# A change to a kernel

A Trainium2 kernel in Tile. Each change is traced through the code before it is run; then its result is given, and at the end why.

## The inputs

From the reference program:

~~~python
D_MODEL = 1024
BATCH = 1
SEQ = 256
DEPTH = 2
EPS = 1e-6
D_FF = 4 * D_MODEL
CONV_CH = D_MODEL // 2
CONV_WIDTH = 31
ATTN_HEAD_DIM = 64
ATTN_HEADS = (D_MODEL // 2) // ATTN_HEAD_DIM
ATTN_WIDTH = ATTN_HEADS * ATTN_HEAD_DIM
MOBA_BLOCK = 256
MOBA_TOP_K = 3
MOBA_Q_CHUNK = 32
AB_IN_WIDTH = 2 * CONV_CH + 3 * ATTN_WIDTH
AB_OUT_WIDTH = CONV_CH + ATTN_WIDTH
LRU_WIDTH = D_MODEL
LRU_HEADS = 8
LRU_BLOCK = LRU_WIDTH // LRU_HEADS
LRU_CONV_WIDTH = 4
LRU_C = 8.0
N_EVEN = (DEPTH + 1) // 2
N_ODD = DEPTH // 2
kernel_name = "hybrid_conformer_moba_rglru_block"
_drawn_inputs = setup_inputs
def setup_inputs(seed: int = 0) -> dict:
    key = jax.random.key(seed)
    ks = iter(jax.random.split(key, 32))
    f32 = jnp.float32
    def nrm(shape, fan_in):
        return jax.random.normal(next(ks), shape, f32) * (fan_in ** -0.5)
    def gain(shape):
        return 1.0 + 0.02 * jax.random.normal(next(ks), shape, f32)
    def bias(shape):
        return 0.01 * jax.random.normal(next(ks), shape, f32)
    x = jax.random.normal(next(ks), (BATCH, SEQ, D_MODEL), f32)
    a_c = jax.random.uniform(next(ks), (N_ODD, LRU_WIDTH), f32, 0.9, 0.999)
    a_base = a_c ** (1.0 / LRU_C)
    lam = jnp.log(a_base) - jnp.log1p(-a_base)
    return {
        "x": x,
        "mix_norm": gain((DEPTH, D_MODEL)),
        "mlp_norm": gain((DEPTH, D_MODEL)),
        "w_up": nrm((DEPTH, D_MODEL, D_FF), D_MODEL),
        "w_down": nrm((DEPTH, D_FF, D_MODEL), D_FF),
        "ab_w_in": nrm((N_EVEN, D_MODEL, AB_IN_WIDTH), D_MODEL),
        "ab_conv_w": nrm((N_EVEN, CONV_WIDTH, CONV_CH), CONV_WIDTH),
        "ab_ln_g": gain((N_EVEN, CONV_CH)),
        "ab_ln_b": bias((N_EVEN, CONV_CH)),
        "ab_w_out": nrm((N_EVEN, AB_OUT_WIDTH, D_MODEL), AB_OUT_WIDTH),
        "c_w_in": nrm((N_ODD, D_MODEL, 2 * LRU_WIDTH), D_MODEL),
        "c_conv_w": nrm((N_ODD, LRU_CONV_WIDTH, LRU_WIDTH), LRU_CONV_WIDTH),
        "c_conv_b": bias((N_ODD, LRU_WIDTH)),
        "c_w_r": nrm((N_ODD, LRU_HEADS, LRU_BLOCK, LRU_BLOCK), LRU_BLOCK),
        "c_b_r": bias((N_ODD, LRU_HEADS, LRU_BLOCK)),
        "c_w_i": nrm((N_ODD, LRU_HEADS, LRU_BLOCK, LRU_BLOCK), LRU_BLOCK),
        "c_b_i": bias((N_ODD, LRU_HEADS, LRU_BLOCK)),
        "c_lambda": lam,
        "c_w_out": nrm((N_ODD, LRU_WIDTH, D_MODEL), LRU_WIDTH),
        "final_norm": gain((D_MODEL,)),
    }
def setup_inputs(seed=0):
    import zlib
    import numpy as np
    out = dict(_drawn_inputs(seed))
    spreads = {}
    factors = {'mix_norm': 2.85,
     'ab_ln_g': 14.1,
     'ab_ln_b': 27.884,
     'c_conv_b': 23.405,
     'c_b_r': 64.0,
     'c_b_i': 81.824,
     'final_norm': 23.476,
     'mlp_norm': 5.207}
    for name, (base, spread) in spreads.items():
        noise = np.random.default_rng([zlib.crc32(name.encode()), seed]).standard_normal(out[name].shape)
        drawn = base * np.exp(spread * noise) if base else spread * noise
        out[name] = __import__('jax').numpy.asarray(drawn.astype(out[name].dtype))
    for name, factor in factors.items():
        out[name] = (out[name] * factor).astype(out[name].dtype)
    return out
~~~

## The kernel

This version passes the check below.

~~~python
from collections import deque
from contextlib import ExitStack
import concourse.bass as bass
import concourse.tile as tile
from concourse import mybir
from concourse._compat import with_exitstack
from concourse.masks import make_identity
F32 = mybir.dt.float32
F32R = mybir.dt.float32r
AF = mybir.ActivationFunctionType
OP = mybir.AluOpType
P = 128
S = 256
D = 1024
KD = D // P
NF = 4096 // P
CONVW = 31
EPS = 1e-6
BIG = 1e30
NRAW = 4
NSPL = 8
LOOK = 3
WARM = (8, 2, 6)
MLP_SHARE = 1
UNIT = 2620
TAP = 396
@with_exitstack
def hybrid_trunk(ctx, tc, x, mix_norm, mlp_norm, w_up, w_down, ab_w_in, ab_conv_w, ab_ln_g, ab_ln_b,
                 ab_w_out, c_w_in, c_conv_w, c_conv_b, c_w_r, c_b_r, c_w_i, c_b_i, c_lambda,
                 c_w_out, final_norm, out):
    nc = tc.nc
    V, A, G, T = nc.vector, nc.scalar, nc.gpsimd, nc.tensor
    consts = ctx.enter_context(tc.tile_pool(name="consts", bufs=1))
    raws = ctx.enter_context(tc.tile_pool(name="raws", bufs=NRAW))
    spl = ctx.enter_context(tc.tile_pool(name="spl", bufs=NSPL))
    act = ctx.enter_context(tc.tile_pool(name="act", bufs=1))
    work = ctx.enter_context(tc.tile_pool(name="work", bufs=2))
    psum = ctx.enter_context(tc.tile_pool(name="psum", bufs=4, space=bass.MemoryType.PSUM))
    ctx.enter_context(tc.manual_schedule(engines={mybir.EngineType.PE,mybir.EngineType.SP}))
    stages = []
    def open_stage(name):
        e = ExitStack()
        stages.append((e, e.enter_context(tc.tile_pool(name=name, bufs=1, reuse_waits="tile"))))
    def close_stage():
        stages.pop()[0].close()
    def st(tag, shape=(P, S), bufs=1):
        return stages[-1][1].tile(list(shape), F32, name=tag, tag=tag, bufs=bufs)
    def bank(tag):
        return psum.tile([P, 512], F32, name="bank" + tag, tag="bank" + tag)
    def wk(tag, shape=(P, S), dt=F32, bufs=2):
        return work.tile(list(shape), dt, name=tag, tag=tag, bufs=bufs)
    open_stage("conv")
    z = st("z", (P, 4, CONVW - 1 + S))
    y = [st(f"y{c}") for c in range(4)]
    ysum = st("ysum")
    gts = [st(f"gt{i}") for i in range(2)]
    open_stage("start")
    pieces, units = [], []
    raw, WH, WL = {}, {}, {}
    at = {"dma": 0, "split": 0}
    share = [0]
    def piece(kind, ap, n):
        pieces.append((kind, ap, n))
        first = len(units)
        for j in range(n):
            units.append((len(pieces) - 1, j))
        return list(range(first, first + n))
    def cols(w, c0, n):
        return piece("k", w.rearrange("(k p) c -> p k c", p=P)[:, :, c0 * P:(c0 + n) * P], n)
    def rows(ap, n=1):
        return piece("r", ap, n)
    def issue(part=None):
        p = at["dma"]
        if p >= len(pieces):
            return
        kind, ap, n = pieces[p]
        a = ap.shape[1]
        lo, hi = part or (0, a)
        if lo == 0:
            raw[p] = raws.tile([P, 2048], F32, name="raw")
        dst = raw[p][:, :n * 1024].rearrange("p (a b) -> p a b", a=a)
        nc.sync.dma_start(dst[:, lo:hi], ap[:, lo:hi])
        if hi == a:
            at["dma"] = p + 1
    def split_next(parts=2):
        u = at["split"]
        at["split"] = u + 1
        p, j = units[u]
        kind, _, n = pieces[p]
        if kind == "k":
            src = raw[p][:, :n * 1024].rearrange("p (k c) -> p k c", k=KD)[:, :, j * P:(j + 1) * P]
        else:
            src = raw[p][:, j * 1024:(j + 1) * 1024].rearrange("p (k c) -> p k c", k=KD)
        wh = spl.tile([P, KD, P], F32R, name="wh")
        wl = spl.tile([P, KD, P], F32R, name="wl")
        st = KD // parts
        for h in range(parts):
            s = slice(h * st, (h + 1) * st)
            A.activation(wh[:, s], src[:, s], AF.Copy)
            eng = G if share[0] > (u * parts + h) % 4 else V
            eng.tensor_tensor(wl[:, s], src[:, s], wh[:, s].bitcast(F32), op=OP.subtract)
        WH[u], WL[u] = wh, wl
        if j == n - 1:
            issue()
    spent = set()
    def ahead(u, parts=2):
        while at["split"] <= min(u, len(units) - 1):
            if at["split"] >= NSPL and at["split"] - NSPL not in spent:
                return
            split_next(parts)
    def weights(u):
        ahead(u)
        assert u in WH, u
        spent.add(u)
        return WH[u], WL[u]
    w_in = ab_w_in[0]
    u_gate, u_val, u_q, u_k, u_o = {}, {}, {}, {}, {}
    wv = w_in.rearrange("(k p) c -> p k c", p=P)[:, :, 2048:2560]
    for c in (0, 1):
        u_gate[c], = cols(w_in, 4 + c, 1)
        u_val[c], = cols(w_in, c, 1)
    u_q[0], u_q[1] = cols(w_in, 8, 2)
    u_k[0], u_k[1] = cols(w_in, 12, 2)
    for c in (2, 3):
        u_gate[c], = cols(w_in, 4 + c, 1)
        u_val[c], = cols(w_in, c, 1)
        if c == 2:
            u_q[c], = cols(w_in, 8 + c, 1)
            u_k[c], = cols(w_in, 12 + c, 1)
    u_v = rows(wv[:, 0:4], 2) + rows(wv[:, 4:8], 2)
    u_q[3], = cols(w_in, 11, 1)
    u_k[3], = cols(w_in, 15, 1)
    wo = ab_w_out[0].rearrange("(k p) c -> p k c", p=P)
    o_order = [4, 5, 6, 7, 0, 1, 2, 3]
    for i in range(0, 8, 2):
        a = o_order[i]
        u_o[a], u_o[a + 1] = rows(wo[:, a:a + 2], 2)
    def mlp_units(layer):
        up, dn = {}, {}
        wd = w_down[layer].rearrange("(f p) c -> p f c", p=P)
        for f in range(0, NF + 4, 2):
            if f < NF:
                up[f], up[f + 1] = cols(w_up[layer], f, 2)
            if f >= 4:
                dn[f - 4], dn[f - 3] = rows(wd[:, f - 4:f - 2], 2)
        return up, dn
    u_up, u_dn = {}, {}
    u_up[0], u_dn[0] = mlp_units(0)
    u_xr, u_gt, u_co = {}, {}, {}
    for c in range(0, 8, 2):
        u_xr[c], u_xr[c + 1] = cols(c_w_in[0], 8 + c, 2)
        if c == 2:
            u_r, = rows(c_w_r[0].rearrange("h i j -> i h j"))
            u_i, = rows(c_w_i[0].rearrange("h i j -> i h j"))
    for c in range(0, 8, 2):
        u_gt[c], u_gt[c + 1] = cols(c_w_in[0], c, 2)
    wco = c_w_out[0].rearrange("(k p) c -> p k c", p=P)
    for i in range(0, 8, 2):
        u_co[i], u_co[i + 1] = rows(wco[:, i:i + 2], 2)
    u_up[1], u_dn[1] = mlp_units(1)
    prologue = ExitStack()
    prologue.enter_context(tc.manual_schedule())
    xrow = st("xrow", (P, 2, D))
    xsrc = x[0].rearrange("(t p) d -> p t d", p=P)
    nc.sync.dma_start(xrow[:, :, 0:512], xsrc[:, :, 0:512])
    mrow = st("mrow", (16, P))
    R = lambda ap: ap.rearrange("a (b p) -> (a b) p", p=P)
    nc.scalar.dma_start(mrow, R(mix_norm))
    issue((0, 4))
    nc.sync.dma_start(xrow[:, :, 512:1024], xsrc[:, :, 512:1024])
    issue((4, 8))
    issue((0, 4))
    issue((4, 8))
    issue()
    issue()
    ones = consts.tile([P, P], F32, name="ones")
    V.memset(ones, 1.0)
    eps_t = consts.tile([P, 1], F32, name="eps")
    V.memset(eps_t, EPS)
    sqrt_warm = consts.tile([P, 1], F32, name="sqrt_warm")
    A.activation(sqrt_warm, eps_t, AF.Sqrt)
    ident = consts.tile([P, P], F32, name="ident")
    make_identity(nc, ident)
    prow = st("prow", (P, P))
    small = [("mlp", R(mlp_norm), 16), ("lng", R(ab_ln_g), 4),
             ("lnb", R(ab_ln_b), 4), ("cw", R(c_conv_w[0]), 32), ("cb", R(c_conv_b), 8),
             ("br", c_b_r[0], 8), ("bi", c_b_i[0], 8), ("lam", R(c_lambda), 8)]
    col0 = {"mix": 0}
    r0 = 16
    G.memset(prow, 0.0)
    wrow = st("wrow", (P, P))
    G.memset(wrow, 0.0)
    nc.sync.dma_start(wrow[:CONVW * 4, :], R(ab_conv_w[0]))
    for name, ap, n in small:
        nc.sync.dma_start(prow[r0:r0 + n, :], ap)
        col0[name] = r0
        r0 += n
    pcol = consts.tile([P, P], F32, name="pcol")
    wcol = consts.tile([P, P], F32, name="wcol")
    def par(name, c):
        i = col0[name] + c
        return pcol[:, i:i + 1]
    def mm3(dst, wpair, k, xpair, first, last):
        wh, wl = wpair
        xh, xl = xpair
        for n, (a, b) in enumerate(((wh, xh), (wh, xl), (wl, xh))):
            T.matmul(dst, lhsT=a[:, k, :], rhs=b, start=first and n == 0, stop=last and n == 2,
                     skip_group_check=True)
    def project(dst, u, xs, order=range(KD)):
        w = weights(u)
        order = list(order)
        for i, k in enumerate(order):
            mm3(dst, w, k, xs[k], i == 0, i == KD - 1)
    def split_act(src, scale, tag, bufs):
        h = wk(tag + "h", dt=F32R, bufs=bufs)
        lo = wk(tag + "l", dt=F32R, bufs=bufs)
        if scale is None:
            A.activation(h, src, AF.Copy)
            V.tensor_tensor(lo, src, h.bitcast(F32), op=OP.subtract)
        else:
            A.activation(h, src, AF.Copy, scale=scale)
            V.scalar_tensor_tensor(lo, src, scale, h.bitcast(F32), op0=OP.mult, op1=OP.subtract)
        return h, lo
    xT = [act.tile([P, S], F32, name=f"xT{k}") for k in range(KD)]
    rstd = act.tile([P, S], F32, name="rstd")
    ssum = act.tile([P, S], F32, name="ssum")
    sumb = act.tile([P, S], F32, name="sumb")
    def residual_chunk(k, acc, gname, g0, xs):
        V.tensor_tensor(xT[k], acc, xT[k], op=OP.add)
        xs[k] = split_act(xT[k], par(gname, g0 + k), "x", KD)
        if k == 0:
            A.activation(ssum, xT[k], AF.Square)
        elif k == KD - 2:
            A.activation(sumb, xT[k], AF.Square)
        else:
            sq = wk("nsq")
            A.activation(sq, xT[k], AF.Square)
            if k < KD - 2:
                G.tensor_tensor(ssum, ssum, sq, op=OP.add)
            else:
                V.tensor_tensor(sumb, sumb, sq, op=OP.add)
    def finish_norm():
        b = bank("b")
        T.matmul(b[:, :S], lhsT=ones, rhs=ssum, start=True, stop=False)
        T.matmul(b[:, :S], lhsT=ones, rhs=sumb, start=False, stop=True)
        A.activation(rstd, b[:, :S], AF.Sqrt, scale=1.0 / D, bias=eps_t)
        V.reciprocal(rstd, rstd)
    bgq = deque()
    def pump(ns):
        while bgq and ns > 0:
            cost, fn = bgq.popleft()
            fn()
            ns -= cost
    warm = bank("b")
    def keep_warm(n):
        for _ in range(n):
            T.matmul(warm[:, :P], lhsT=ones, rhs=ones, start=True, stop=True)
    keep_warm(WARM[0])
    xs = {}
    xb = {}
    T.transpose(warm[:, :16], mrow, ident[:16, :16])
    V.tensor_copy(pcol[:, :16], warm[:, :16])
    def x_transpose(k):
        xb[k] = bank("a")
        for t in range(2):
            T.transpose(xb[k][:, t * P:(t + 1) * P], xrow[:, t, k * P:(k + 1) * P], ident)
        V.tensor_copy(xT[k], xb[k][:, :S])
    share[0] = 4
    for k in range(4):
        x_transpose(k)
        if k:
            xs[k - 1] = split_act(xT[k - 1], par("mix", k - 1), "x", KD)
        if k == 1:
            split_next(4)
    bg0, bv0 = bank("b"), bank("b")
    wg0, wv0 = weights(u_gate[0]), None
    for k in range(4, KD + 4):
        if k < KD:
            x_transpose(k)
        if k <= KD:
            xs[k - 1] = split_act(xT[k - 1], par("mix", k - 1), "x", KD)
        if k == 4:
            split_next(4)
            wv0 = weights(u_val[0])
        mm3(bg0[:, :S], wg0, k - 4, xs[k - 4], k == 4, k == KD + 3)
        if k >= 6:
            mm3(bv0[:, :S], wv0, k - 6, xs[k - 6], k == 6, False)
    for k in range(6, KD):
        mm3(bv0[:, :S], wv0, k, xs[k], False, k == KD - 1)
    ahead(u_gate[1])
    scr = st("scr", (P, D))
    rcol = act.tile([P, 2], F32, name="rcol")
    for t in range(2):
        V.tensor_tensor_reduce(scr, xrow[:, t, :], xrow[:, t, :], 1.0, 0.0, op0=OP.mult, op1=OP.add,
                               accum_out=rcol[:, t:t + 1])
    A.activation(rcol, rcol, AF.Sqrt, scale=1.0 / D, bias=eps_t)
    V.reciprocal(rcol, rcol)
    diag = st("diag", (P, 2, P))
    for t in range(2):
        V.tensor_scalar(diag[:, t], ident, rcol[:, t:t + 1], None, op0=OP.mult)
    G.memset(z[:, :, :CONVW - 1], 0.0)
    def conv_tap(c, j):
        src = z[:, c, j:j + S]
        w = wcol[:, j * 4 + c:j * 4 + c + 1]
        if j == 0:
            V.tensor_scalar(y[c], src, w, None, op0=OP.mult)
        else:
            V.scalar_tensor_tensor(y[c], src, w, y[c], op0=OP.mult, op1=OP.add)
    def slot(u, emit, tail, dve):
        emit()
        ahead(u + LOOK)
        pump(UNIT - dve)
        tail()
    def add_taps(c):
        for j in range(CONVW):
            bgq.append((TAP, lambda c=c, j=j: conv_tap(c, j)))
            if c and j == 8:
                if c == 1:
                    bgq.append((0, lambda: A.activation(ysum, y[0], AF.Copy)))
                else:
                    bgq.append((0, lambda c=c: G.tensor_tensor(ysum, ysum, y[c - 1], op=OP.add)))
    vgb = {0: (bg0, bv0)}
    def gate_unit(c):
        vgb[c] = (bank("b"), bank("b"))
        project(vgb[c][0][:, :S], u_gate[c], xs)
    def gate_tail(c):
        gt = gts[c % 2]
        V.tensor_tensor(gt, vgb[c][0][:, :S], rstd, op=OP.mult)
        A.activation(gt, gt, AF.Sigmoid)
        G.tensor_tensor(gt, gt, rstd, op=OP.mult)
    def val_unit(c):
        project(vgb[c][1][:, :S], u_val[c], xs)
    def val_tail(c):
        V.tensor_tensor(z[:, c, CONVW - 1:], vgb[c][1][:, :S], gts[c % 2], op=OP.mult)
        add_taps(c)
    def first_tail():
        b = bank("a")
        for t in range(2):
            T.matmul(b[:, t * P:(t + 1) * P], lhsT=ones, rhs=diag[:, t], start=t == 0, stop=True,
                     skip_group_check=True)
        T.transpose(b[:, 256:384], wrow, ident)
        T.transpose(b[:, 384:512], prow, ident)
        V.tensor_copy(rstd, b[:, :S])
        V.tensor_copy(wcol, b[:, 256:384])
        V.tensor_copy(pcol[:, 16:], b[:, 400:512])
        gate_tail(0)
        val_tail(0)
        gate_tail(1)
    slot(u_gate[1], lambda: gate_unit(1), first_tail, 2000)
    close_stage()
    open_stage("attention")
    bias = st("bias", (P, 8, 384))
    dist = st("lg", (P, 384), bufs=2)
    G.iota(dist[:, :P], pattern=[[-1, P]], base=0, channel_multiplier=1,
           allow_small_or_imprecise_dtypes=True)
    G.iota(dist[:, P:], pattern=[[-1, 2 * P]], base=P, channel_multiplier=1,
           allow_small_or_imprecise_dtypes=True)
    for lo in (0, 2 * P):
        G.affine_select(dist[:, lo:lo + P], dist[:, lo:lo + P], pattern=[[-1, P]],
                        compare_op=OP.is_ge, fill=BIG, base=0, channel_multiplier=1)
    def make_bias(hs):
        for h in hs:
            A.activation(bias[:, h, :], dist, AF.Copy, scale=2.0 ** -(h + 1))
    vt = st("vt", (P, 2, 512))
    qT = [st(f"qT{c}") for c in range(4)]
    kT = [st(f"kT{c}") for c in range(4)]
    bv2 = []
    def v_unit(i):
        if i == 0:
            bv2.extend((bank("a"), bank("a")))
        wh, wl = (w.rearrange("p (a b) c -> p a (b c)", a=2) for w in weights(u_v[i]))
        for a in range(2):
            k = 2 * i + a
            xh, xl = xs[k]
            for t in range(2):
                s = slice(t * P, (t + 1) * P)
                for n, (p, q) in enumerate(((xh, wh), (xl, wh), (xh, wl))):
                    T.matmul(bv2[t], lhsT=p[:, s], rhs=q[:, a, :], start=k == 0 and n == 0,
                             stop=k == KD - 1 and n == 2)
    def v_tail():
        for t in range(2):
            A.activation(vt[:, t, :], bv2[t], AF.Copy, scale=rcol[:, t:t + 1])
    qkb = {}
    def qk_slot(u, dst, scale, *tails):
        def emit():
            qkb[u] = bank("b")
            project(qkb[u][:, :S], u, xs)
        def tail():
            V.scalar_tensor_tensor(dst, qkb[u][:, :S], scale, rstd, op0=OP.mult, op1=OP.mult)
            for f, h in tails:
                f(h)
        slot(u, emit, tail, 400 + sum(DVE_COST.get(f.__name__, 0) for f, h in tails))
    pT, oB, pr = {}, {}, {}
    def scores(h):
        c, r = divmod(h, 2)
        r = slice(64 * r, 64 * r + 64)
        b = bank("b")
        T.matmul(b[:, :P], lhsT=qT[c][r, :P], rhs=kT[c][r, :P], start=True, stop=True)
        T.matmul(b[:, P:384], lhsT=qT[c][r, P:], rhs=kT[c][r, :], start=False, stop=True,
                 skip_group_check=True)
        lg = st("lg", (P, 384), bufs=2)
        mn = wk("mn", (P, 2), bufs=4)
        den = wk("den", (P, 2), bufs=4)
        for t, s in enumerate((slice(0, P), slice(P, 384))):
            V.tensor_tensor_reduce(lg[:, s], b[:, s], bias[:, h, s], 1.0, 3.0e38, op0=OP.add, op1=OP.min,
                                   accum_out=mn[:, t:t + 1])
        for t, s in enumerate((slice(0, P), slice(P, 384))):
            A.activation(lg[:, s], lg[:, s], AF.Exp, scale=-1.0, bias=mn[:, t:t + 1],
                         accum_out=den[:, t:t + 1])
        V.reciprocal(den, den)
        for t, s in enumerate((slice(0, P), slice(P, 384))):
            A.activation(lg[:, s], lg[:, s], AF.Copy, scale=den[:, t:t + 1])
        pr[h] = lg
    def probs_t(h):
        b = bank("b")
        for i in range(3):
            T.transpose(b[:, i * P:(i + 1) * P], pr[h][:, i * P:(i + 1) * P], ident)
        t = st("pT", (P, 384), bufs=6)
        A.activation(t, b[:, :384], AF.Copy)
        pT[h] = t
    mx = {}
    def pv(h):
        c, r = divmod(h, 2)
        if r == 0:
            oB[c] = bank("b")
        o = oB[c][64 * r:64 * r + 64]
        vs = slice(64 * h, 64 * h + 64)
        T.matmul(o[:, :S], lhsT=vt[:, 0, vs], rhs=pT[h][:, :S], start=True, stop=False)
        T.matmul(o[:, P:S], lhsT=vt[:, 1, vs], rhs=pT[h][:, S:384], start=False, stop=True)
        if r == 1:
            hh = wk("mh", dt=F32R, bufs=KD)
            ll = wk("ml", dt=F32R, bufs=KD)
            of = st("of", bufs=2)
            A.activation(of, oB[c][:, :S], AF.Copy)
            A.activation(hh, of, AF.Copy)
            V.tensor_tensor(ll, of, hh.bitcast(F32), op=OP.subtract)
            mx[4 + c] = (hh, ll)
    def accumulators():
        t = [bank("a") for _ in range(4)]
        return [t[c // 2][:, (c % 2) * S:(c % 2 + 1) * S] for c in range(KD)]
    def out_rows(accs, u, xp, first):
        w = weights(u)
        for c in range(KD):
            for n, (a, b) in enumerate(((w[0], xp[0]), (w[0], xp[1]), (w[1], xp[0]))):
                T.matmul(accs[c], lhsT=a[:, c, :], rhs=b, start=first and n == 0 and c % 2 == 0,
                         stop=False, skip_group_check=True)
    def out_cols(accs, us, xps, done):
        ws = [weights(u) for u in us]
        for c0 in range(0, KD, 2):
            for c in (c0, c0 + 1):
                for i, (w, xp) in enumerate(zip(ws, xps)):
                    for n, (a, b) in enumerate(((w[0], xp[0]), (w[0], xp[1]), (w[1], xp[0]))):
                        T.matmul(accs[c], lhsT=a[:, c, :], rhs=b, start=False,
                                 stop=n == 2 and i == len(us) - 1, skip_group_check=True)
            done(c0)
            done(c0 + 1)
    def next_norm(accs, gname, g0, new):
        def done(c):
            residual_chunk(c, accs[c], gname, g0, new)
        return done
    def ln_mean():
        b = bank("b")
        T.matmul(b[:, :S], lhsT=ones, rhs=ysum, start=True, stop=False)
        T.matmul(b[:, :S], lhsT=ones, rhs=y[3], start=False, stop=True)
        mean = st("mean")
        A.activation(mean, b[:, :S], AF.Copy, scale=1.0 / 512)
        sq = [ysum, wk("nsq"), wk("nsq"), sumb]
        for c in range(4):
            V.tensor_tensor(y[c], y[c], mean, op=OP.subtract)
            A.activation(sq[c], y[c], AF.Square)
            if c == 1:
                G.tensor_tensor(ysum, ysum, sq[c], op=OP.add)
        V.tensor_tensor(sumb, sumb, sq[2], op=OP.add)
    def ln_out():
        b = bank("b")
        T.matmul(b[:, :S], lhsT=ones, rhs=ysum, start=True, stop=False)
        T.matmul(b[:, :S], lhsT=ones, rhs=sumb, start=False, stop=True)
        rs = st("mean")
        A.activation(rs, b[:, :S], AF.Sqrt, scale=1.0 / 512, bias=eps_t)
        V.reciprocal(rs, rs)
        for c in range(4):
            V.tensor_tensor(y[c], y[c], rs, op=OP.mult)
            A.activation(y[c], y[c], AF.Silu, scale=par("lng", c), bias=par("lnb", c))
        for c in range(4):
            mx[c] = split_act(y[c], None, "m", KD)
    DVE_COST = {"scores": 850, "pv": 170}
    SC, PT, PV = scores, probs_t, pv
    slot(u_val[1], lambda: val_unit(1), lambda: (val_tail(1), make_bias((0, 1))), 400)
    qk_slot(u_q[0], qT[0], -0.125, (make_bias, (2, 3)))
    qk_slot(u_q[1], qT[1], -0.125, (make_bias, (4, 5)))
    qk_slot(u_k[0], kT[0], 1.0, (make_bias, (6, 7)))
    qk_slot(u_k[1], kT[1], 1.0, (SC, 0))
    slot(u_gate[2], lambda: gate_unit(2), lambda: (gate_tail(2), scores(1)), 1200)
    slot(u_val[2], lambda: val_unit(2), lambda: (val_tail(2), scores(2), probs_t(0)), 1200)
    qk_slot(u_q[2], qT[2], -0.125, (SC, 3), (PT, 1))
    qk_slot(u_k[2], kT[2], 1.0, (PT, 2))
    slot(u_gate[3], lambda: gate_unit(3), lambda: (gate_tail(3), probs_t(3)), 400)
    slot(u_val[3], lambda: val_unit(3), lambda: (val_tail(3), scores(4)), 1200)
    slot(u_v[0], lambda: v_unit(0), lambda: scores(5), 850)
    slot(u_v[1], lambda: v_unit(1), lambda: probs_t(4), 0)
    slot(u_v[2], lambda: v_unit(2), lambda: probs_t(5), 0)
    slot(u_v[3], lambda: v_unit(3), v_tail, 0)
    qk_slot(u_q[3], qT[3], -0.125, (PV, 0), (PV, 1))
    qk_slot(u_k[3], kT[3], 1.0, (PV, 2), (PV, 3))
    accs = accumulators()
    slot(u_o[4], lambda: out_rows(accs, u_o[4], mx[4], True), lambda: (scores(6), pv(4), pv(5)), 1200)
    slot(u_o[5], lambda: out_rows(accs, u_o[5], mx[5], False), lambda: scores(7), 900)
    slot(u_o[6], lambda: out_rows(accs, u_o[6], mx[6], False), lambda: probs_t(6), 0)
    pump(1e9)
    probs_t(7)
    pv(6)
    ln_mean()
    pv(7)
    ln_out()
    out_rows(accs, u_o[7], mx[7], False)
    prologue.close()
    ahead(u_o[3])
    xs = {}
    out_cols(accs, [u_o[c] for c in range(4)], [mx[c] for c in range(4)], next_norm(accs, "mlp", 0, xs))
    def mlp(layer, xs, last):
        LAG = 3
        TAIL = 3
        hid, held = {}, []
        accs = None
        share[0] = MLP_SHARE
        for f in range(NF + LAG):
            if f < NF:
                b = bank("b")
                project(b[:, :S], u_up[layer][f], xs)
                held.append((f, b))
                if f == 1:
                    finish_norm()
                if f >= 1:
                    for g, b in held:
                        t = wk("relu")
                        V.scalar_tensor_tensor(t, b[:, :S], 0.0, rstd, op0=OP.max, op1=OP.mult)
                        A.activation(t, t, AF.Square)
                        hid[g] = split_act(t, None, "f", LAG + 3)
                    held = []
                ahead(u_up[layer][f] + LOOK)
            d = f - LAG
            if d < 0 or d >= NF - TAIL:
                continue
            if d == 0:
                accs = accumulators()
            u = u_dn[layer][d]
            if last:
                down_rows(accs, u, hid[d], d)
            else:
                out_rows(accs, u, hid[d], d == 0)
            ahead(u + LOOK)
        fs = range(NF - TAIL, NF)
        return accs, [u_dn[layer][f] for f in fs], [hid[f] for f in fs]
    accs, us, hs = mlp(0, xs, False)
    xs = {}
    out_cols(accs, us, hs, next_norm(accs, "mix", KD, xs))
    close_stage()
    close_stage()
    open_stage("layer1")
    spx = st("spx", (P, 3, KD))
    lamc = pcol[:, col0["lam"]:col0["lam"] + KD]
    e, s2, sp = spx[:, 0], spx[:, 1], spx[:, 2]
    A.activation(e, lamc, AF.Abs)
    A.activation(e, e, AF.Exp, scale=-1.0)
    V.tensor_scalar(s2, e, 2.0, None, op0=OP.add)
    V.reciprocal(s2, s2)
    V.tensor_tensor(e, e, s2, op=OP.mult)
    V.tensor_tensor(s2, e, e, op=OP.mult)
    V.memset(sp, 1.0 / 17)
    for n in range(15, 0, -2):
        V.tensor_tensor(sp, sp, s2, op=OP.mult)
        V.tensor_scalar(sp, sp, 1.0 / n, None, op0=OP.add)
    V.tensor_tensor(sp, sp, e, op=OP.mult)
    V.tensor_scalar(e, lamc, -1.0, 0.0, op0=OP.mult, op1=OP.max)
    V.scalar_tensor_tensor(sp, sp, 2.0, e, op0=OP.mult, op1=OP.add)
    V.tensor_scalar(e, sp, -8.0, None, op0=OP.mult)
    V.tensor_scalar(s2, sp, 8.0, None, op0=OP.mult)
    neg8, pos8 = e, s2
    xc, xcs, gi, gr, hseq = {}, {}, {}, {}, {}
    def xr_proj(c):
        b = bank("b")
        project(b[:, :S], u_xr[c], xs)
        ahead(u_xr[c] + LOOK)
        return b
    def xr_chunk(c, b=None):
        b = b or xr_proj(c)
        xp = st("xp", (P, 3 + S), 2)
        G.memset(xp[:, :3], 0.0)
        V.tensor_tensor(xp[:, 3:], b[:, :S], rstd, op=OP.mult)
        t = st(f"xc{c}")
        V.tensor_scalar(t, xp[:, 0:S], par("cw", c), par("cb", c), op0=OP.mult, op1=OP.add)
        for j in range(1, 4):
            V.scalar_tensor_tensor(t, xp[:, j:j + S], par("cw", j * KD + c), t, op0=OP.mult, op1=OP.add)
        xc[c] = t
        xcs[c] = split_act(t, None, "m", KD)
    wri = {}
    def gates(c):
        if not wri:
            for n, u in (("r", u_r), ("i", u_i)):
                wri[n] = weights(u)
        b = bank("b")
        for n, name in enumerate("ri"):
            w = wri[name]
            for m, (p, q) in enumerate(((w[0], xcs[c][0]), (w[0], xcs[c][1]), (w[1], xcs[c][0]))):
                T.matmul(b[:, n * S:(n + 1) * S], lhsT=p[:, c, :], rhs=q, start=n == 0 and m == 0,
                         stop=m == 2, skip_group_check=True)
        r = st("gr", bufs=4)
        i = st("gi", bufs=4)
        A.activation(r, b[:, :S], AF.Sigmoid, bias=par("br", c))
        A.activation(i, b[:, S:], AF.Sigmoid, bias=par("bi", c))
        gr[c], gi[c] = r, i
    def recur_a(c):
        a = st("ga", bufs=4)
        A.activation(a, gr[c], AF.Exp, scale=neg8[:, c:c + 1])
        A.activation(gr[c], gr[c], AF.Tanh, scale=pos8[:, c:c + 1])
        a2 = st("a2", bufs=2)
        G.tensor_tensor(a2, a, a, op=OP.mult)
        V.scalar_tensor_tensor(gr[c], a2, 1.0, gr[c], op0=OP.add, op1=OP.mult)
        G.tensor_tensor(gi[c], gi[c], xc[c], op=OP.mult)
        ga[c] = a
    ga = {}
    def recur_b(c):
        A.activation(gr[c], gr[c], AF.Sqrt)
    def recur_c(c):
        V.tensor_tensor(gi[c], gi[c], gr[c], op=OP.mult)
        V.tensor_tensor_scan(xc[c], ga[c], gi[c], 0.0, op0=OP.mult, op1=OP.add)
    ym = {}
    def gate_chunk(c):
        b = bank("b")
        project(b[:, :S], u_gt[c], xs)
        g = st("gg", bufs=8)
        V.tensor_tensor(g, b[:, :S], rstd, op=OP.mult)
        ym[c] = g
        ahead(u_gt[c] + LOOK)
    def gate_out(c):
        A.activation(ym[c], ym[c], AF.Gelu_apprx_tanh)
        V.tensor_tensor(ym[c], ym[c], xc[c], op=OP.mult)
        mx[c] = split_act(ym[c], None, "m", KD)
    mx = {}
    share[0] = 3
    b0, b1 = xr_proj(0), xr_proj(1)
    finish_norm()
    xr_chunk(0, b0)
    xr_chunk(1, b1)
    xr_chunk(2)
    xr_chunk(3)
    gates(0)
    gates(1)
    xr_chunk(4)
    gates(2)
    gates(3)
    xr_chunk(5)
    for c in range(4):
        recur_a(c)
    for c in range(4):
        recur_b(c)
    xr_chunk(6)
    for c in range(4):
        recur_c(c)
    xr_chunk(7)
    gates(4)
    gates(5)
    gate_chunk(0)
    gates(6)
    gate_chunk(1)
    gates(7)
    for c in range(4, 8):
        recur_a(c)
    for c in range(4, 8):
        recur_b(c)
    gate_chunk(2)
    for c in range(4, 8):
        recur_c(c)
    for c in range(3, 8):
        gate_chunk(c)
        gate_out(c - 3)
    for c in range(5, 8):
        gate_out(c)
    accs = accumulators()
    for c in range(4):
        out_rows(accs, u_co[c], mx[c], c == 0)
        ahead(u_co[c] + LOOK)
    xs = {}
    out_cols(accs, [u_co[c] for c in range(4, 8)], [mx[c] for c in range(4, 8)],
             next_norm(accs, "mlp", KD, xs))
    close_stage()
    open_stage("tail")
    gfin = st("gfin", (P, D))
    G.dma_start(gfin, bass.AP(tensor=final_norm.tensor, offset=final_norm.offset, ap=[[0, P], [1, D]]))
    def down_mm(accs, w, hp, t, half, first, last):
        s = slice(t * P, (t + 1) * P)
        wv3 = [q.rearrange("p (a b) c -> p a (b c)", a=2)[:, half, :] for q in w]
        for n, (p, q) in enumerate(((hp[0], wv3[0]), (hp[1], wv3[0]), (hp[0], wv3[1]))):
            T.matmul(accs[2 * t + half], lhsT=p[:, s], rhs=q, start=first and n == 0,
                     stop=last and n == 2, skip_group_check=True)
    def down_rows(accs8, u, hp, d):
        banks = accs8
        w = weights(u)
        for t in range(2):
            for half in range(2):
                down_mm(banks, w, hp, t, half, d == 0, False)
        if 4 <= d < 20:
            k, t = divmod(d - 4, 2)
            T.matmul(banks[2 * t + k // 4][:, (k % 4) * P:(k % 4 + 1) * P],
                     lhsT=xT[k][:, t * P:(t + 1) * P], rhs=ident, start=False, stop=False,
                     skip_group_check=True)
    acc2 = accumulators
    accumulators = lambda: [bank("a") for _ in range(4)]
    banks, us, hs = mlp(1, xs, True)
    ws = [weights(u) for u in us]
    fcol = st("fcol", (P, 4, 2))
    o_dst = out[0].rearrange("(t p) d -> p t d", p=P)
    for t in range(2):
        xg = st("xg", (P, D), 2)
        for half in range(2):
            for i in range(len(us)):
                down_mm(banks, ws[i], hs[i], t, half, False, i == len(us) - 1)
            bk = banks[2 * t + half]
            hsl = slice(half * 512, (half + 1) * 512)
            sc = st("fsq", (P, 512))
            A.activation(sc, bk, AF.Square, accum_out=fcol[:, half, t:t + 1])
            V.tensor_tensor(xg[:, hsl], bk, gfin[:, hsl], op=OP.mult)
        V.tensor_tensor(fcol[:, 2, t:t + 1], fcol[:, 0, t:t + 1], fcol[:, 1, t:t + 1], op=OP.add)
        A.activation(fcol[:, 2, t:t + 1], fcol[:, 2, t:t + 1], AF.Sqrt, scale=1.0 / D, bias=eps_t)
        V.reciprocal(fcol[:, 3, t:t + 1], fcol[:, 2, t:t + 1])
        A.activation(xg[:, :512], xg[:, :512], AF.Copy, scale=fcol[:, 3, t:t + 1])
        V.tensor_scalar(xg[:, 512:], xg[:, 512:], fcol[:, 3, t:t + 1], None, op0=OP.mult)
        nc.sync.dma_start(o_dst[:, t, :], xg)
    close_stage()
_INS = ['x', 'mix_norm', 'mlp_norm', 'w_up', 'w_down', 'ab_w_in', 'ab_conv_w', 'ab_ln_g', 'ab_ln_b',
        'ab_w_out', 'c_w_in', 'c_conv_w', 'c_conv_b', 'c_w_r', 'c_b_r', 'c_w_i', 'c_b_i', 'c_lambda',
        'c_w_out', 'final_norm']
_OUTS = [((1, 256, 1024), 'float32')]
def kernel(**inputs):
    import numpy as _np
    import concourse.bacc as _bacc
    import concourse.tile as _tile
    from concourse import mybir as _mybir
    from concourse.bass_utils import run_bass_kernel_spmd as _run
    nc = _bacc.Bacc("TRN2", target_bir_lowering=False, num_devices=1)
    arrays, args = {}, []
    for name in _INS:
        a = _np.ascontiguousarray(inputs[name])
        arrays[f"in_{name}_dram"] = a
        args.append(nc.dram_tensor(f"in_{name}_dram", a.shape, _mybir.dt.from_np(a.dtype), kind="ExternalInput").ap())
    for i, (shape, dtype) in enumerate(_OUTS):
        dt = _mybir.dt.from_np(_np.dtype(dtype))
        args.append(nc.dram_tensor(f"out_{i}_dram", shape, dt, kind="ExternalOutput").ap())
    with _tile.TileContext(nc) as tc:
        hybrid_trunk(tc, *args)
    r = _run(nc, [arrays], core_ids=[0])
    got = tuple(r.results[0][f"out_{i}_dram"] for i in range(len(_OUTS)))
    return got[0]
~~~

## The check

Each version is built for the chip and then run in the instruction-level simulator with its race detector on. The run must end, and the outputs must be finite and agree with the reference within bounds. A version can fail by a data race, a semaphore race, a deadlock, NaN or inf, wrong values, a read of memory that it has not written, or a refusal by the build. The simulator fills memory that was never written with NaN and refuses most reads of bytes that still belong to an earlier tile. Tile gives a tile its slot at its first write; tiles of one tag take their slots in the order in which the code first writes them, while other ready work may be reordered; a deadlock over slots is found when the kernel is built.

## Change 1, to the kernel above

~~~diff
--- before.py
+++ after.py
@@ -19,7 +19,7 @@
 BIG = 1e30
 NRAW = 4
 NSPL = 8
-LOOK = 3
+LOOK = 5
 WARM = (8, 2, 6)
 MLP_SHARE = 1
 UNIT = 2620
@@ -273,6 +273,7 @@
         if k == 1:
             split_next(4)
     bg0, bv0 = bank("b"), bank("b")
+    share[0] = 4
     wg0, wv0 = weights(u_gate[0]), None
     for k in range(4, KD + 4):
         if k < KD:
@@ -287,7 +288,8 @@
             mm3(bv0[:, :S], wv0, k - 6, xs[k - 6], k == 6, False)
     for k in range(6, KD):
         mm3(bv0[:, :S], wv0, k, xs[k], False, k == KD - 1)
-    ahead(u_gate[1])
+    share[0] = 0
+    ahead(u_val[1])
     scr = st("scr", (P, D))
     rcol = act.tile([P, 2], F32, name="rcol")
     for t in range(2):
@@ -306,9 +308,17 @@
             V.tensor_scalar(y[c], src, w, None, op0=OP.mult)
         else:
             V.scalar_tensor_tensor(y[c], src, w, y[c], op0=OP.mult, op1=OP.add)
+    later, sooner = [], []
     def slot(u, emit, tail, dve):
+        for f in sooner:
+            f()
+        sooner.clear()
         emit()
         ahead(u + LOOK)
+        todo = later[:]
+        later.clear()
+        for f in todo:
+            f()
         pump(UNIT - dve)
         tail()
     def add_taps(c):
@@ -327,10 +337,10 @@
         gt = gts[c % 2]
         V.tensor_tensor(gt, vgb[c][0][:, :S], rstd, op=OP.mult)
         A.activation(gt, gt, AF.Sigmoid)
-        G.tensor_tensor(gt, gt, rstd, op=OP.mult)
     def val_unit(c):
         project(vgb[c][1][:, :S], u_val[c], xs)
     def val_tail(c):
+        V.tensor_tensor(gts[c % 2], gts[c % 2], rstd, op=OP.mult)
         V.tensor_tensor(z[:, c, CONVW - 1:], vgb[c][1][:, :S], gts[c % 2], op=OP.mult)
         add_taps(c)
     def first_tail():
@@ -407,10 +417,12 @@
         for t, s in enumerate((slice(0, P), slice(P, 384))):
             A.activation(lg[:, s], lg[:, s], AF.Exp, scale=-1.0, bias=mn[:, t:t + 1],
                          accum_out=den[:, t:t + 1])
-        V.reciprocal(den, den)
-        for t, s in enumerate((slice(0, P), slice(P, 384))):
-            A.activation(lg[:, s], lg[:, s], AF.Copy, scale=den[:, t:t + 1])
         pr[h] = lg
+        def normalise():
+            V.reciprocal(den, den)
+            for t, s in enumerate((slice(0, P), slice(P, 384))):
+                A.activation(lg[:, s], lg[:, s], AF.Copy, scale=den[:, t:t + 1])
+        later.append(normalise)
     def probs_t(h):
         b = bank("b")
         for i in range(3):
@@ -433,7 +445,7 @@
             of = st("of", bufs=2)
             A.activation(of, oB[c][:, :S], AF.Copy)
             A.activation(hh, of, AF.Copy)
-            V.tensor_tensor(ll, of, hh.bitcast(F32), op=OP.subtract)
+            sooner.append(lambda: V.tensor_tensor(ll, of, hh.bitcast(F32), op=OP.subtract))
             mx[4 + c] = (hh, ll)
     def accumulators():
         t = [bank("a") for _ in range(4)]
@@ -485,34 +497,38 @@
             mx[c] = split_act(y[c], None, "m", KD)
     DVE_COST = {"scores": 850, "pv": 170}
     SC, PT, PV = scores, probs_t, pv
-    slot(u_val[1], lambda: val_unit(1), lambda: (val_tail(1), make_bias((0, 1))), 400)
+    share[0] = 3
+    slot(u_val[1], lambda: val_unit(1), lambda: (val_tail(1), make_bias((0, 1))), 700)
     qk_slot(u_q[0], qT[0], -0.125, (make_bias, (2, 3)))
     qk_slot(u_q[1], qT[1], -0.125, (make_bias, (4, 5)))
+    share[0] = 4
     qk_slot(u_k[0], kT[0], 1.0, (make_bias, (6, 7)))
     qk_slot(u_k[1], kT[1], 1.0, (SC, 0))
     slot(u_gate[2], lambda: gate_unit(2), lambda: (gate_tail(2), scores(1)), 1200)
-    slot(u_val[2], lambda: val_unit(2), lambda: (val_tail(2), scores(2), probs_t(0)), 1200)
+    slot(u_val[2], lambda: val_unit(2), lambda: (val_tail(2), scores(2), probs_t(0)), 1500)
     qk_slot(u_q[2], qT[2], -0.125, (SC, 3), (PT, 1))
     qk_slot(u_k[2], kT[2], 1.0, (PT, 2))
     slot(u_gate[3], lambda: gate_unit(3), lambda: (gate_tail(3), probs_t(3)), 400)
-    slot(u_val[3], lambda: val_unit(3), lambda: (val_tail(3), scores(4)), 1200)
+    slot(u_val[3], lambda: val_unit(3), lambda: (val_tail(3), scores(4)), 1500)
     slot(u_v[0], lambda: v_unit(0), lambda: scores(5), 850)
     slot(u_v[1], lambda: v_unit(1), lambda: probs_t(4), 0)
     slot(u_v[2], lambda: v_unit(2), lambda: probs_t(5), 0)
     slot(u_v[3], lambda: v_unit(3), v_tail, 0)
-    qk_slot(u_q[3], qT[3], -0.125, (PV, 0), (PV, 1))
-    qk_slot(u_k[3], kT[3], 1.0, (PV, 2), (PV, 3))
+    qk_slot(u_q[3], qT[3], -0.125)
+    qk_slot(u_k[3], kT[3], 1.0, (PV, 0), (PV, 1))
     accs = accumulators()
-    slot(u_o[4], lambda: out_rows(accs, u_o[4], mx[4], True), lambda: (scores(6), pv(4), pv(5)), 1200)
-    slot(u_o[5], lambda: out_rows(accs, u_o[5], mx[5], False), lambda: scores(7), 900)
+    slot(u_o[4], lambda: out_rows(accs, u_o[4], mx[4], True), lambda: (scores(6), pv(2), pv(3)), 1200)
+    slot(u_o[5], lambda: out_rows(accs, u_o[5], mx[5], False), lambda: (scores(7), pv(4), pv(5)), 900)
     slot(u_o[6], lambda: out_rows(accs, u_o[6], mx[6], False), lambda: probs_t(6), 0)
     pump(1e9)
     probs_t(7)
     pv(6)
+    pv(7)
+    for f in later + sooner:
+        f()
+    out_rows(accs, u_o[7], mx[7], False)
     ln_mean()
-    pv(7)
     ln_out()
-    out_rows(accs, u_o[7], mx[7], False)
     prologue.close()
     ahead(u_o[3])
     xs = {}
~~~

### Trace

1. The diff, in order.
   - `LOOK` goes from 3 to 5: `wh`/`wl` (8 slots each), `raw` (4 slots).
   - `share[0]` becomes 4, then 0, later 3, then 4: this picks G or V for the `wl` subtraction.
   - `ahead(u_val[1])` replaces `ahead(u_gate[1])`.
   - `later` and `sooner` are lists drained inside `slot`.
   - The multiply of `gts` by `rstd` moves from G in `gate_tail` to V in `val_tail`.
   - Softmax normalisation becomes a deferred closure over `den` and `lg`.
   - The write of `ll` in `pv` is deferred; it touches `ml` and `of`.
   - Pump budgets change; pv(0..5) move one slot later.
   - pv(7) and `out_rows` of u_o[7] move ahead of `ln_mean`.

2. Unit numbers: gate0=0, val0=1, gate1=2, val1=3, q0=4, q1=5, k0=6, k1=7, gate2=8, val2=9, q2=10, k2=11, gate3=12, val3=13, v0..v3=14..17, q3=18, k3=19, o4..o7=20..23, o0..o3=24..27. Slots consume them in this order. After unit u is emitted, `ahead(u + 5)` needs unit u-3 in `spent`, and that unit's matmuls are already emitted. First trip: u=2 splits through 7 with no reuse. Middle: u=9 splits 14, which reuses 6. Last: u=22 splits 27, which reuses 19. Each reused slot has all its readers earlier in program order, which matters because the prologue fixes every engine's order.

3. Do the raw loads keep up? Pieces 0..3 are issued up front, and each finished piece issues one more. Units 4..7 sit in pieces 4 and 5, issued by the splits of units 0 and 1. Their DMAs wait for those earlier splits to finish reading, so unit 7 has its data source before its split is emitted.

4. MLP, relative units: up0..3=0..3, up4=4, up5=5, dn0=6, dn1=7, up6=8, up7=9, dn2=10, dn3=11. Use order is 0,1,2,3,6,4,7,5,10,8,11,9. After 3, `ahead(8)` needs 0. After 6, `ahead(11)` needs 1,2,3. After 4 and 7, `ahead(12)` needs 4, already spent. After 5 and 10, `ahead(15)` needs 5,6,7. At the end dn28=60, `ahead(65)` needs 56 and 57, which are up30 and up31, both used. `out_cols` then takes 61..63, split already; no held unit's slot is asked for before its matmuls.

5. Layer 1 has one unit pair marked spent early: `wri[n] = weights(u)` in gates(0), while `gates` reads it until gates(7). Relative: xr0..3=0..3, r=4, i=5, xr4..7=6..9, gt0..7=10..17. Can the longer look-ahead close a cycle? After xr5 (7), `ahead(12)` now emits the split of gt2 while r's slot is still held. Suppose it had to wait for gates(7) on PE. PE before gates(7) needs xr6=8, xr7=9, gt0=10, gt1=11. Those are split by xr3 (`ahead(8)`) and xr4 (`ahead(11)`), all first-written before 12. gt2 is consumed after gates(7). The prologue has closed, so A, V and G are not held to code order and may run `xr_chunk` and the recurrences past the waiting split. SP carries only raw loads here, and those for units 8..11 precede the blocked ones. With the old `LOOK`, xr7's `ahead(12)` already placed the same split before gates(4); the new position adds no PE need beyond units 8..11. No cycle.

6. Is every `probs_t(h)` after its normalisation? scores(0) is in k1's tail and normalised in the gate2 slot; probs_t(0) is in val2's tail. scores(1): gate2, normalised in val2, transposed in q2. scores(2): val2, q2, k2. scores(3): q2, k2, gate3. scores(4): val3, v0, v1. scores(5): v0, v1, v2. scores(6): o4, o5, o6. scores(7): o5, normalised in o6, then the loose probs_t(7). `todo` drains before `tail()`, so no fresh closure is lost, and `lg` and `den` are locals of each call.

7. `lg` has two slots and `dist` holds the first. scores(2) wants the slot of lg0, whose reader probs_t(0) is issued just after it. V's reduce therefore waits for PE's transposes. Those need normalise(0), placed on V and A in the gate2 slot, ahead of that reduce, and a `bankb` slot freed by earlier readers. Then scores(3) waits for probs_t(1), whose normalise is in val2. Had the closure been queued behind the waiting reduce there would be a cycle; it is ahead of it. `den` and `mn` have four slots and each is done within a slot or two.

8. `pT` has six slots. pT6 is written in o6's tail and needs pv(0), now in k3's tail; pT7 needs pv(1), same place. `vt` is written by `v_tail` before any pv.

9. Who writes `ll` before `out_rows`? pv(1) in k3's tail appends; o4's slot runs `sooner` before `emit()`. pv(3) in o4's tail feeds o5, pv(5) in o5's tail feeds o6. pv(7) is followed by `for f in later + sooner`, then `out_rows` with mx[7]. `later` is empty there, since o6 drained normalise(7). `of` has two slots; of(2) in o5's tail waits for of(0)'s subtraction, issued at o4's start. `ml` tiles are first written in creation order.

10. `gts`: first_tail runs gate_tail(0), val_tail(0), gate_tail(1); each `val_tail(c)` scales its buffer by `rstd` once, before `z`. gate_tail(2) overwrites gts[0] after val_tail(0). `rstd` is unchanged until `finish_norm`. The operands are all SBUF fp32, legal for V.

11. G receives only SBUF operands in the subtraction (`raw`, `wh`, `wl`), in line with the Trainium skill's "PSUM — Partial Sum Buffer", which bars GpSimd from PSUM. Shapes match on V as well.

12. Moved tail: `pump(1e9)` still completes `y` and `ysum` before `ln_mean`. `out_rows` of unit 23 uses the four `banka` accumulators with `start` false; `ln_mean` uses `bankb` and later writes `ysum`, `sumb`. pv(6) and pv(7) share one `bankb` tile as before. `qk_slot(u_q[3], ...)` with empty tails gives a sum of 0, which is valid.

13. Weighing: no read loses its writer, no arithmetic changes beyond engine and order, and the buffers do not grow. The riskiest new access is the earlier split of gt2 while `u_r` is still held; it is closed by units 8..11 being split first and by gates(7) preceding `gate_chunk(2)`. Next is the `lg` wait at scores(2), closed by the drain of `todo` before `tail()`. The forecast is a pass, with a small residue for slot scheduling in layer 1.

Verdict before the run: it passes the check (chance of passing: 87 in 100).

### Result

The version passed the check.

## Why change 1 passed

A near version read memory that it had not written, or went out of bounds:

~~~text
RuntimeError: Attempt to read data for sbuf tensor ml_1135 (id: 157) accessed memory that's uninitialized
~~~

From that version to this one:

~~~diff
--- before.py
+++ after.py
@@ -20,5 +20,5 @@
 NRAW = 4
 NSPL = 8
-LOOK = 3
+LOOK = 5
 WARM = (8, 2, 6)
 MLP_SHARE = 1
@@ -309,6 +309,9 @@
         else:
             V.scalar_tensor_tensor(y[c], src, w, y[c], op0=OP.mult, op1=OP.add)
-    later = []
+    later, sooner = [], []
     def slot(u, emit, tail, dve):
+        for f in sooner:
+            f()
+        sooner.clear()
         emit()
         ahead(u + LOOK)
@@ -443,5 +446,5 @@
             A.activation(of, oB[c][:, :S], AF.Copy)
             A.activation(hh, of, AF.Copy)
-            later.append(lambda: V.tensor_tensor(ll, of, hh.bitcast(F32), op=OP.subtract))
+            sooner.append(lambda: V.tensor_tensor(ll, of, hh.bitcast(F32), op=OP.subtract))
             mx[4 + c] = (hh, ll)
     def accumulators():
@@ -522,5 +525,5 @@
     pv(6)
     pv(7)
-    for f in later:
+    for f in later + sooner:
         f()
     out_rows(accs, u_o[7], mx[7], False)
~~~

The easiest place to break is the low half of the attention output. `pv` makes `ll` and puts it in `mx[4 + c]`, but the subtraction that fills it now runs later, from `sooner`.

pv(1) queues it in k3's tail. The o4 slot runs `for f in sooner: f()` before `emit()`, so `out_rows(accs, u_o[4], mx[4], True)` finds it written. pv(3) and pv(5) feed o5 and o6 the same way. For pv(7), `for f in later + sooner` stands before `out_rows(accs, u_o[7], mx[7], False)`.

The near version used `later.append(...)` for this subtraction. `slot` drains `later` only after `emit()` and `ahead`. The o4 matmuls with `xp[1]` were therefore emitted before any write of that `ml` tile. The message names `ml_1135` as uninitialized; the reader is likely the first such matmul of o4, which the message does not name.

The deciding rule comes from the code and the message: the first write must precede the read in emission order, since nothing in this kernel makes a read wait for a write not yet emitted. The normalise closures may stay in `later`, because their reader `probs_t` sits in a tail at least one slot on, or, for `probs_t(7)`, after the last slot, which has drained `later`.

The trace in hindsight. The forecast was right. Step 9 decided it: it asks who writes `ll` before `out_rows` and places the `sooner` drain before `emit()` for o4, o5 and o6, and the final loop before o7. Recounted: o4..o7 are units 20..23; `ahead(u + 5)` reuses unit u-3; in layer 1, xr5 (7) asks for 12, which needs `r` (4) in `spent`, and xr7 (9) asked for it under the old `LOOK`. Step 13 ranked the gt2 split and the `lg` wait as riskiest; the near run failed on `ml`, which step 9 had closed. The result settles the slot doubt in layer 1 for build and simulator; no chip run is shown.

To carry over. When a tile's only write is deferred into a queue, check for each reader that the queue is drained before that reader is emitted, including the readers inside `emit()` and those after the last slot.
